# A change to a kernel

A Trainium2 kernel in Tile. Each change is traced through the code before it is run; then its result is given, and at the end why.

## The inputs

From the reference program:

~~~python
D_MODEL = 2048
BATCH = 1
SEQ = 512
DEPTH = 1
CONV_WIDTH = D_MODEL // 2
CONV_KERNEL = 31
ATTN_WIDTH = D_MODEL - CONV_WIDTH
N_HEADS = 16
HEAD_DIM = ATTN_WIDTH // N_HEADS
MIX_WIDTH = CONV_WIDTH + ATTN_WIDTH
DILATED_PATTERNS = ((128, 1), (512, 4), (2048, 16))
SPLITS = (CONV_WIDTH, CONV_WIDTH, CONV_WIDTH, ATTN_WIDTH, ATTN_WIDTH, ATTN_WIDTH, ATTN_WIDTH)
IN_WIDTH = sum(SPLITS)
SPLIT_POINTS = tuple(int(i) for i in np.cumsum(SPLITS)[:-1])
RMS_EPS = 1e-6
LN_EPS = 1e-5
MASK_VALUE = -1e30
kernel_name = "hybrid_conformer_conv_dilated_attn"
_drawn_inputs = setup_inputs
def setup_inputs(seed: int = 0) -> dict:
    key = jax.random.key(seed)
    ks = jax.random.split(key, 13)
    f32 = jnp.float32
    nrm = lambda k, shape, scale: jax.random.normal(k, shape, f32) * scale
    return {
        "x": nrm(ks[0], (BATCH, SEQ, D_MODEL), 1.0),
        "norm_g": 1.0 + nrm(ks[1], (DEPTH, D_MODEL), 0.02),
        "w_in": nrm(ks[2], (DEPTH, D_MODEL, IN_WIDTH), D_MODEL ** -0.5),
        "conv_w": nrm(ks[3], (DEPTH, CONV_KERNEL, CONV_WIDTH), CONV_KERNEL ** -0.5),
        "conv_b": nrm(ks[4], (DEPTH, CONV_WIDTH), 0.01),
        "conv_norm_g": 1.0 + nrm(ks[5], (DEPTH, CONV_WIDTH), 0.02),
        "conv_norm_b": nrm(ks[6], (DEPTH, CONV_WIDTH), 0.01),
        "conv_pw_w": nrm(ks[7], (DEPTH, CONV_WIDTH, CONV_WIDTH), CONV_WIDTH ** -0.5),
        "conv_pw_b": nrm(ks[8], (DEPTH, CONV_WIDTH), 0.01),
        "q_norm_g": 1.0 + nrm(ks[9], (DEPTH, HEAD_DIM), 0.02),
        "k_norm_g": 1.0 + nrm(ks[10], (DEPTH, HEAD_DIM), 0.02),
        "w_out": nrm(ks[11], (DEPTH, MIX_WIDTH, D_MODEL), MIX_WIDTH ** -0.5),
    }
def setup_inputs(seed=0):
    import zlib
    import numpy as np
    out = dict(_drawn_inputs(seed))
    spreads = {}
    factors = {'norm_g': 6.809,
     'conv_b': 36.335,
     'conv_norm_g': 33.959,
     'conv_norm_b': 64.0,
     'conv_pw_b': 52.396,
     'q_norm_g': 8.0,
     'k_norm_g': 8.0}
    for name, (base, spread) in spreads.items():
        noise = np.random.default_rng([zlib.crc32(name.encode()), seed]).standard_normal(out[name].shape)
        drawn = base * np.exp(spread * noise) if base else spread * noise
        out[name] = jnp.asarray(drawn.astype(out[name].dtype))
    for name, factor in factors.items():
        out[name] = (out[name] * factor).astype(out[name].dtype)
    return out
~~~

## The kernel

This version passes the check below. Parts that the changes do not touch are left out, as marked.

~~~python
import math
from contextlib import ExitStack
import numpy as np
import concourse.bass as bass
import concourse.tile as tile
from concourse import mybir
from concourse._compat import with_exitstack
F32 = mybir.dt.float32
R32 = mybir.dt.float32r
F16 = mybir.dt.float16
BF16 = mybir.dt.bfloat16
I32 = mybir.dt.int32
AF = mybir.ActivationFunctionType
OP = mybir.AluOpType
AX = mybir.AxisListType
P = 128
S = 512
D = 2048
C = 1024
KC = D // P
NT = S // P
TAPS = 31
DH = 64
RING = 8
PARTS = 4
FIRST = 2
SLOTS = 35
LP = 4
H = S // 2
WARM = 9
KU = 4
PERIOD = {0: 32, 1: 32}
PHASE = 2
START = 180
NORM_FROM = 37
PACE = 1230
RMS_EPS = 1e-6
LN_EPS = 1e-5
QK_SHIFT = 10
P_SHIFT = 14
V_SHIFT = 13
G_SHIFT = 8
TOP = 15
GROUPS = [("vg", 0), ("vg", 1), ("vg", 2), ("vg", 3), ("q", 0), ("k", 0), ("v", 0), ("bg", 0), ("q", 1), ("k", 1), ("v", 1),
          ("ag", 0), ("ag", 1), ("bg", 1), ("pw", 0), ("pw", 1)]
GROUPS += [(kind, g) for kind in ("wb", "wa") for g in range(4)]
OUT_K = {"wb": (2,), "wa": (3, 0, 1)}
SEVEN = (("vg", 3), ("q", 0), ("v", 0))
LAST_SEVEN = SEVEN[-1]
SUM_FROM = 58
SUM_STEP = 10
PACE_2 = 1480
MEASURE = 12
IN_W1 = [g for g in GROUPS if g[0] in ("vg", "q", "k", "v", "ag", "bg")]
def count_table():
    d = 384 + np.arange(P)[:, None] - np.arange(S)[None, :]
    n = np.zeros(d.shape)
    for window, step in ((128, 1), (512, 4), (2048, 16)):
        n += (d >= 0) & (d <= window) & (d % step == 0)
    return np.where(n > 0, np.log(np.maximum(n, 1.0)), -1e30).astype(np.float32)
class Weighed:
    def __init__(self, engine):
        self.engine, self.load = engine, 0.0
    def __getattr__(self, name):
        def call(out, src, *args, **kw):
            n = max(math.prod(a.shape[1:]) for a in (out, src) if hasattr(a, "shape"))
            self.load += (START if n >= H else START // 2) + n * 25 // 24
            return getattr(self.engine, name)(out, src, *args, **kw)
        return call
@with_exitstack
def layer(ctx: ExitStack, tc: tile.TileContext, xt, w1, w2, w3, g_in, conv_w, conv_b,
          ln_g, ln_b, pw_b, q_g, k_g, table, out):
    nc = tc.nc
    A, G, T = nc.scalar, nc.gpsimd, nc.tensor
    V = Weighed(nc.vector)
    pool = lambda name, bufs, **kw: ctx.enter_context(tc.tile_pool(name=name, bufs=bufs, **kw))
    PS = bass.MemoryType.PSUM
    const = pool("const", 1)
    raw_pool = pool("raw", RING)
    part_pool = pool("parts", PARTS)
    slots = pool("slots", SLOTS)
    tmp = pool("tmp", 4)
    small = pool("small", 4)
    wide = pool("wide", 8)
    att = pool("att", 4)
    lin_ps = pool("lin_ps", LP, space=PS)
    s_ps = pool("s_ps", 8 - LP, space=PS)
    ctx.enter_context(tc.manual_schedule())
    def slot(name):
        return slots.tile([P, S], F32, name=name, tag="slot")
    def wide_tile(name, shape, dt):
        return wide.tile(shape, dt, name=name, tag="wide")
    def temp(name, dt=F32, shape=None):
        return tmp.tile(shape or [P, S], dt, name=name, tag="tmp")
    def col(name, **kw):
        return small.tile([P, 1], F32, name=name, **kw)
    calendar = {}
    clock = [-1]
    def after(n, fn):
        calendar.setdefault(clock[0] + max(n, 1), []).append(fn)
    ones = const.tile([P, P], F32, name="ones")
    V.memset(ones, 1.0)
    ones16 = const.tile([P, P], BF16, name="ones16")
    V.memset(ones16, 1.0)
    gcol = const.tile([P, KC], F32, name="gcol")
    nc.scalar.dma_start(gcol, g_in)
    A.activation(small.tile([P, 1], F32, name="warm", bufs=1), ones[:, 0:1], AF.Copy)
    cw = const.tile([P, 8, TAPS], F32, name="cw")
    cb = const.tile([P, 8], F32, name="cb")
    lng = const.tile([P, 8], F32, name="lng")
    lnb = const.tile([P, 8], F32, name="lnb")
    pwb = const.tile([P, 8], F32, name="pwb")
    qg = const.tile([P, DH], F32, name="qg")
    kg = const.tile([P, DH], F32, name="kg")
    tab = const.tile([P, S], F32, name="tab")
    wz = const.tile([P, P], F16, name="wz")
    G.memset(wz, 0.0)
    wps = s_ps.tile([P, S], F32, name="ps_s")
    for _ in range(WARM):
        T.matmul(wps, wz, wz[:, None, :].to_broadcast([P, NT, P]), start=True, stop=True)
    half = const.tile([P, 1], F32, name="half")
# ... lines 122 to 124 left out
    ident = const.tile([P, P], F16, name="ident")
    V.tensor_scalar(ident, jp, 0.0, None, op0=OP.is_equal)
    def load_consts():
        for t, src in ((cw, conv_w), (cb, conv_b), (lng, ln_g), (lnb, ln_b), (pwb, pw_b), (tab, table)):
            nc.sync.dma_start(t, src)
        for t, src in ((qg, q_g), (kg, k_g)):
            nc.sync.dma_start(t, src.partition_broadcast(P))
    gmax = const.tile([P, 1], F32, name="gmax")
    ginv = const.tile([P, 1], F32, name="ginv")
    gp = qg
    sc = const.tile([P, 1], F32, name="sc")
    nsc = const.tile([P, 1], F32, name="nsc")
    def rsqrt(ap):
        G.tensor_tensor(ap, ap, half.to_broadcast(list(ap.shape)), op=OP.pow)
    def pow2_floor(ap):
        V.tensor_scalar(ap.bitcast(I32), ap.bitcast(I32), 0x7F800000, None, op0=OP.bitwise_and)
    def score_consts():
        V.tensor_mul(gp, qg, kg)
        V.tensor_reduce(gmax, gp, axis=AX.X, op=OP.max, apply_absolute_value=True)
        V.tensor_scalar(gmax, gmax, 1e-30, None, op0=OP.max)
        pow2_floor(gmax)
        V.reciprocal(ginv, gmax)
        V.tensor_scalar(gp, gp, ginv, None, op0=OP.mult)
        f = 2.0 ** (-2 * QK_SHIFT) * DH ** -0.5
        V.tensor_scalar(sc, gmax, f, None, op0=OP.mult)
        V.tensor_scalar(nsc, gmax, -f, None, op0=OP.mult)
        V.tensor_scalar(tab, tab, ginv, 1.0 / f, op0=OP.mult, op1=OP.mult)
    junk = const.tile([P, KU * S], mybir.dt.uint8, name="junk")
    def row_squares(src, acc, n, scale=1.0):
        with nc.allow_low_precision(reason="a bound"):
            A.activation(junk[:, :n], src, AF.Square, scale=scale, accum_out=acc)
    def bound(name, sums, done, top=TOP):
        bufs = 8 if name == "w" else 1
        scale = small.tile([P, 1], F32, name=f"{name}s", bufs=bufs)
        inv = small.tile([P, 1], F32, name=f"{name}i", bufs=bufs)
        n = sums.shape[-1]
        def sum_up():
            ps = s_ps.tile([P, S], F32, name="ps_s")
            T.matmul(ps[:, 0:n], ones16, sums, start=True, stop=True)
            V.tensor_reduce(scale, ps[:, 0:n], axis=AX.X, op=OP.add)
            G.tensor_scalar(scale, scale, 1e-30, 2.0 ** (-2 * top), op0=OP.max, op1=OP.mult)
            rsqrt(scale)
        def finish():
            pow2_floor(scale)
            V.reciprocal(inv, scale)
            done(scale, inv)
        after(2, sum_up)
        after(4, finish)
    gs = const.tile([P, KC], F32, name="gs")
    xinv = const.tile([P, 1], F32, name="xinv")
    def x_consts():
        gsq = small.tile([P, 1], BF16, name="gsq", bufs=1)
        row_squares(gcol, gsq, KC)
        def done(scale, inv):
            V.tensor_scalar(gs, gcol, scale, None, op0=OP.mult)
            V.tensor_copy(xinv, inv)
        after(2, lambda: bound("g", gsq, done, G_SHIFT))
    scales = {}
    def u_consts():
        usq = small.tile([P, 2], BF16, name="usq", bufs=1)
        row_squares(lng, usq[:, 0:1], 8, scale=33.0 * 2 ** 0.5)
        row_squares(lnb, usq[:, 1:2], 8, scale=2 ** 0.5)
        after(2, lambda: bound("u", usq, lambda s, i: scales.update(u=(s, i))))
    units = []
    for kind, g in GROUPS:
        if kind == "pw":
            units += [(w2, g, p, kind, g) for p in range(8 // KU)]
        elif kind in OUT_K:
# ... lines 193 to 200 left out
    raw, parts, sums, to_measure, wscale = {}, {}, {}, {}, {}
    def load(i, cuts=(0, KU)):
        if i < len(units):
            w, g, p = units[i][:3]
            raw[i] = raw_pool.tile([P, KU, S], F32, name="wf")
            for a, b in zip(cuts, cuts[1:]):
                load_part(i, a, b)
    def load_part(i, a, b):
        w, g, p = units[i][:3]
        nc.sync.dma_start(raw[i][:, a:b, :], w[g, :, p * KU + a:p * KU + b, :])
    def measure(i):
        if n_exact <= i < len(units):
# ... lines 213 to 215 left out
            if group not in sums:
                sums[group] = small.tile([P, len(mine)], BF16, name="wsum")
# ... lines 218 to 223 left out
    def exact_hi(n):
        i, k = divmod(n, KU)
        wt = parts[i, k] = part_pool.tile([P, 2, S], R32, name="wr", tag="part")
        A.activation(wt[:, 0], raw[i][:, k], AF.Copy)
    def exact_lo(n):
        i, k = divmod(n, KU)
        wt = parts[i, k]
        V.tensor_tensor(wt[:, 1], raw[i][:, k], wt[:, 0].bitcast(F32), op=OP.subtract)
        if k == KU - 1:
            raw.pop(i)
            load(i + RING)
            after(max(6, 32 - 3 * i - 5 * (8 - RING)), lambda: measure(i + RING))
    def split_hi(i):
        if i < n_plain:
            parts[i] = [part_pool.tile([P, KU, S], F16, name=n, tag="part") for n in ("wh", "wl")]
            A.activation(parts[i][0], raw[i], AF.Copy, scale=wscale[units[i][3:]][0])
    def of_next(i):
        return units[min(i + 4, len(units) - 1)][3:]
    def split_lo(i):
        if i < n_plain:
            wh, wl = parts[i]
            V.scalar_tensor_tensor(wl, raw.pop(i), wscale[units[i][3:]][0], wh, op0=OP.mult, op1=OP.subtract)
            load(i + RING)
            after(11 if of_next(i) in SEVEN else 9, lambda: measure(i + RING))
    def split16(src, scale, name):
        t = slots.tile([P, 2, S], F16, name=name, tag="slot")
        A.activation(t[:, 0, :], src, AF.Copy, scale=scale)
        after(1, lambda: V.scalar_tensor_tensor(t[:, 1, :], src, scale, t[:, 0, :], op0=OP.mult, op1=OP.subtract))
        return t[:, 0, :], t[:, 1, :]
    xr, xraw, x16 = {}, {}, {}
    xacc = slot("xacc")
    def fetch_x(k):
        xraw[k] = slot("x")
        nc.sync.dma_start(xraw[k], xt[k * P:(k + 1) * P, :])
    def split_x(k):
# ... lines 259 to 262 left out
        elif k < 8:
            t = att.tile([P, 2, S], R32, name="xr", tag="att")
            h, l = t[:, 0, :], t[:, 1, :]
        else:
            h, l = (slots.tile([P, S], R32, name=n, tag="slot") for n in ("hh", "hl"))
        g = gcol[:, k:k + 1]
        A.activation(h, x, AF.Copy, scale=g)
        V.scalar_tensor_tensor(l, x, g, h.bitcast(F32), op0=OP.mult, op1=OP.subtract)
        xr[k] = (h, l)
    def square_x(k):
        if k == 0:
            A.activation(xacc, xraw[k], AF.Square)
        else:
            t = temp("xsq")
            A.activation(t, xraw[k], AF.Square)
            V.tensor_tensor(xacc, xacc, t, op=OP.add)
    def norm_x(k):
        t = xn[k] = slot("xn")
        V.scalar_tensor_tensor(t, xraw.pop(k), gs[:, k:k + 1], rrow, op0=OP.mult, op1=OP.mult)
        n = slots.tile([P, 2, S], F16, name="x16", tag="slot")
        x16[k] = (n[:, 0, :], n[:, 1, :])
        after(1, lambda: A.activation(n[:, 0, :], t, AF.Copy))
        after(3, lambda: V.tensor_tensor(n[:, 1, :], t, n[:, 0, :], op=OP.subtract))
    xn, tx, tx_pair = {}, {}, []
    def sum_x(j):
# ... lines 288 to 291 left out
        if j % 2 == 0:
            tx_pair[:] = [p.tile([P, 2, 2, 2, H], F16, name="tx", tag=tag) for p, tag in ((wide, "wide"), (att, "att"))]
# ... lines 294 to 298 left out
        both = lambda t: t.rearrange("p (n t) -> p n t", n=2)
        def high():
            for t, s in zip(to, (t12, t34)):
                A.activation(t[:, :, 0], both(s), AF.Copy)
        def low():
            for t, s in zip(to, (t12, t34)):
                V.tensor_tensor(t[:, :, 1], both(s), t[:, :, 0], op=OP.subtract)
        after(1, high)
        after(2, low)
    rstd = const.tile([P, NT], F32, name="rstd")
    rrow = slot("rrow")
    def token_rsqrt(acc, n, eps, c, row):
        pt = s_ps.tile([P, S], F32, name="ps_s")
# ... lines 312 to 323 left out
        ps = s_ps.tile([P, S], F32, name="ps_s")
        for i, d in enumerate(diag):
            T.matmul(ps, ones.bitcast(R32), d, start=i == 0, stop=i == 1)
        A.activation(row, ps, AF.Copy)
    def tri(ps, a, b, first, last, more=False):
        (ah, al), (bh, bl) = a, b
        T.matmul(ps, ah, bh, start=first, stop=False, skip_group_check=more)
        T.matmul(ps, ah, bl, start=False, stop=False, skip_group_check=more)
        T.matmul(ps, al, bh, start=False, stop=last, skip_group_check=more)
    u, cv, bg, ag = {}, {}, {}, {}
    vs = {}
    oscale, glu, escale, agw = {}, {}, {}, {}
    def evac_scale(group):
        if group not in escale:
            other = {"pw": "u", "wa": "yab", "wb": "yb0"}.get(group[0])
            e = escale[group] = small.tile([P, 1], F32, name="esc")
            G.tensor_tensor(e, wscale[group][1], scales[other][1] if other else xinv, op=OP.mult)
        return escale[group]
# ... lines 342 to 346 left out
            def finish():
                V.tensor_mul(t, t, u.pop((i, 0)))
                u[i] = u.pop((i, 1))
# ... lines 350 to 367 left out
                V.scalar_tensor_tensor(t, ps, evac_scale(("vg", g)), glu.pop(i), op0=OP.mult, op1=OP.mult)
    def evac_gate(store, group, m, ps):
        if group == ("ag", 0):
            if m % 2 == 0:
                agw[m // 2] = wide_tile("ag2", [P, 2, S], F32)
            t = agw[m // 2][:, m % 2, :]
        else:
            t = slot("gate")
        A.activation(t, ps, AF.Silu, scale=evac_scale(group))
        store[4 * group[1] + m] = t
    by_block = lambda t: t.rearrange("p (b d) -> p b d", d=P)
    def turn_qk(to, t, src):
        nc.sync.dma_start(to[:, :, :, t * P:(t + 1) * P].rearrange("p d h t -> p (d h) t"),
                          src.rearrange("p d h t -> p (d h t)"), transpose=True)
    by_head = lambda t: t.rearrange("p (h d) -> p h d", d=DH)
    def norm_qk(store, z, sq, n, to):
        ss = small.tile([P, 8], F32, name="ss")
        got = {}
        def reduce():
            V.reduce_sum(ss, by_head(sq), axis=AX.X)
            f = 2.0 ** (-2 * QK_SHIFT)
            V.tensor_scalar(ss, ss, f / DH, f * RMS_EPS, op0=OP.mult, op1=OP.add)
            rsqrt(ss)
        def scale():
            V.tensor_mul(by_head(z), by_head(z), ss[:, :, None].to_broadcast([P, 8, DH]))
        def high():
            got["hl"] = temp("qhl", F16, [P, NT, 2, P])
            A.activation(got["hl"][:, :, 0], by_block(z), AF.Copy)
        def low():
            hl_t = got["hl"]
            V.tensor_tensor(hl_t[:, :, 1], by_block(z), hl_t[:, :, 0], op=OP.subtract)
            if store not in qk:
                qk[store] = [wide_tile("qk4", [P, 2, 2, S], F16) for _ in range(2)]
            to(qk[store], hl_t)
        for m, fn in zip(n, (reduce, scale, high, low)):
            after(m, fn)
    qk = {}
    def evac_qk(half_i, t, ps, is_k):
        r = evac_scale(("k" if is_k else "q", half_i))
        z = slot("z")
        sq = temp("sq")
        if is_k:
            V.scalar_tensor_tensor(by_head(z), by_head(ps), r, gp[:, None, :].to_broadcast([P, 8, DH]),
                                   op0=OP.mult, op1=OP.mult)
        else:
            A.activation(z, ps, AF.Copy, scale=r)
        A.activation(sq, ps, AF.Square, scale=r)
        n = [2, 6 + 4 * t, 7 + 4 * t, 9 + 4 * t]
        if is_k and ("v", half_i) in SEVEN:
            n = [4 + 5 * (t > 0), 10 + 2 * t + 2 * (t > 0), 11 + 2 * t + 2 * (t > 0), 13 + 2 * t + 2 * (t > 0)]
        norm_qk(("k" if is_k else "q", half_i), z, sq, n,
                lambda to, src: [turn_qk(to[x], t, src[:, 2 * x:2 * x + 2]) for x in range(2)])
    vscale = {}
    def begin_v(half_i):
        e = evac_scale(("v", half_i))
        osc = oscale[half_i] = small.tile([P, 1], F32, name="osc", bufs=2)
        G.tensor_scalar(osc, e, 2.0 ** (V_SHIFT - P_SHIFT), None, op0=OP.mult)
        vs[half_i] = [wide_tile("v2", [P, 2, 8, 2 * DH], F16) for _ in range(NT // 2)]
    def evac_v(half_i, t, ps):
        if t == 0:
            begin_v(half_i)
        to = vs[half_i][t // 2][:, t % 2]
        A.activation(to[:, :, :DH], by_head(ps), AF.Copy, scale=2.0 ** -V_SHIFT)
        after(2, lambda: V.scalar_tensor_tensor(to[:, :, DH:], by_head(ps), 2.0 ** -V_SHIFT, to[:, :, :DH],
                                                op0=OP.mult, op1=OP.subtract))
    u16 = {}
    def conv():
        for i0 in range(0, 8, 2):
            while i0 + 1 not in u:
                yield 1
            for i in (i0, i0 + 1):
                cv[i] = slot("cv")
                A.activation(cv[i], u[i], AF.Identity, scale=cw[:, i, TAPS - 1:TAPS], bias=cb[:, i:i + 1])
            yield 2
            for j in range(TAPS - 2, -1, -1):
                d = TAPS - 1 - j
                for i in (i0, i0 + 1):
                    V.scalar_tensor_tensor(cv[i][:, d:], u[i][:, :S - d], cw[:, i, j:j + 1], cv[i][:, d:],
                                           op0=OP.mult, op1=OP.add)
                    yield 0
            u.pop(i0), u.pop(i0 + 1)
            if i0 == 0:
                acc = slot("lnacc")
                V.tensor_add(acc, cv[0], cv[1])
            elif i0 < 6:
                for i in (i0, i0 + 1):
                    V.tensor_add(acc, acc, cv[i])
                    yield 0
        wait[1] = True
        for i in (6, 7):
            V.tensor_add(acc, acc, cv[i])
        yield 3
        while any(0 <= clock[0] - n < 8 for n in at_pair.values()):
            yield 1
        mean = s_ps.tile([P, S], F32, name="ps_s")
        T.matmul(mean, ones, acc, start=True, stop=True)
        yield 1
        mean_sb = temp("mean")
        A.activation(mean_sb, mean, AF.Copy, scale=1.0 / C)
        acc = None
        yield 2
        acc2 = slot("lnacc2")
        squares = []
# ... lines 471 to 486 left out
        c = small.tile([P, NT], F32, name="lncol")
# ... lines 488 to 503 left out
    WIDTH = [P * (i + 1) for i in range(NT)]
    FROM = [sum(WIDTH[:i]) for i in range(NT)]
    ALL = sum(WIDTH)
    def put_y(part, i, y):
        whole, n, at = ("b0", 4, i) if part == "b0" else ("ab", 12, i + 8 * (part == "b1"))
        if whole not in ysum:
            ysum[whole] = small.tile([P, n], BF16, name=f"ysum{whole}", bufs=1)
# ... lines 511 to 513 left out
            def done(s, v):
                scales["yb0"] = (s, v)
                for k in range(n):
                    after(1 + 2 * k, lambda k=k: y16.update({k + 8: split16(yf["b0"].pop(k), s, "y16")}))
# ... lines 518 to 533 left out
        def rest():
            V.tensor_add(t2, b22, t1)
            V.tensor_sub(t4, b21, t2)
# ... lines 537 to 539 left out
    def y_parts(s, v):
        scales["yab"] = (s, v)
        place = {}
        def block(name, k):
            with_ = {"b11": "t4", "b21": "t1", "t3": "t2", "t4c": "t3c", "t2c": "t1c"}.get(name)
            if name == "b22":
                if k % 2 == 0:
                    place["b22", k // 2] = slots.tile([P, 2, 2, H], F16, name="y16", tag="slot")
                t = place["b22", k // 2][:, k % 2]
            elif with_:
                place[with_, k] = slots.tile([P, 2, 2, H], F16, name="y16", tag="slot")
# ... lines 551 to 557 left out
        def plain(k):
            t = slots.tile([P, 2, S], F16, name="y16", tag="slot")
            src = yf["b1"].pop(k)
            y16[12 + k] = (t[:, 0], t[:, 1])
            for b, f in ((1, 0), (2, H)):
                if k >= 2 or b == 1:
                    tparts[f"b{k // 2 + 1}{b}c", k % 2] = (t[:, 0, f:f + H], t[:, 1, f:f + H])
            A.activation(t[:, 0], src, AF.Copy, scale=s)
            after(1, lambda: V.scalar_tensor_tensor(t[:, 1], src, s, t[:, 0], op0=OP.mult, op1=OP.subtract))
        n = 1
        for name in ("b11", None, "t4", "b21", "t1", "t3", "t2", "b22", "t4c", "t3c", "t2c", "t1c"):
            for k in range(2 if name and name[-1] == "c" else 4):
                after(n, lambda name=name, k=k: block(name, k) if name else plain(k))
                n += 1
    def gate_o(i):
        if i in ob and i in bg:
            y = bg.pop(i)
            V.scalar_tensor_tensor(y, ob.pop(i), oscale[i // 4], y, op0=OP.mult, op1=OP.mult)
            put_y(f"b{i // 4}", i % 4, y)
    def two_heads(pair):
        hf, p4 = divmod(pair, 4)
        halves = (slice(0, DH), slice(DH, P))
        st = [small.tile([P, 4 * NT], F32, name=f"st{a}") for a in range(2)]
        top, neg, total, root = ([t[:, j * NT:(j + 1) * NT] for t in st] for j in range(4))
        x = [att.tile([P, ALL], F32, name="sx", tag="att") for _ in range(2)]
        got = {}
        def scores(tiles):
            ps = {}
            for group in tiles:
                for a in range(2):
                    bank = s_ps.tile([P, S], F32, name="ps_s")
                    for n, i in enumerate(group):
                        f = sum(WIDTH[j] for j in group[:n])
                        ps[i, a] = bank[:, f:f + WIDTH[i]]
            order = [i for group in tiles for i in group]
            for i in order:
                w = WIDTH[i]
                for n, (q, k) in enumerate(((0, 0), (0, 1), (1, 0))):
                    for a, rows in enumerate(halves):
                        T.matmul(ps[i, a], qk["q", hf][p4 // 2][rows, p4 % 2, q, i * P:w],
                                 qk["k", hf][p4 // 2][rows, p4 % 2, k, :w], start=n == 0, stop=n == 2)
            for i in order:
                w = WIDTH[i]
                for a in range(2):
                    V.tensor_tensor_reduce(x[a][:, FROM[i]:FROM[i] + w], ps[i, a], tab[:, S - w:], scale=1.0, scalar=-3e38,
                                           op0=OP.add, op1=OP.max, accum_out=top[a][:, i:i + 1])
        def shift(a):
            V.tensor_scalar(neg[a], top[a], nsc, None, op0=OP.mult)
        def exps(a, i):
            xi = x[a][:, FROM[i]:FROM[i] + WIDTH[i]]
            A.activation(xi, xi, AF.Exp, scale=sc, bias=neg[a][:, i:i + 1], accum_out=total[a][:, i:i + 1])
        def roots(a):
            V.tensor_scalar(total[a], total[a], 2.0 ** -P_SHIFT, None, op0=OP.mult)
            V.reciprocal(root[a], total[a])
        def high(a, i):
            if i == 0:
                got["p", a] = att.tile([P, 2 * ALL], F16, name="hl", tag="att")
            xi = x[a][:, FROM[i]:FROM[i] + WIDTH[i]]
            hi, r = got["p", a][:, FROM[i]:FROM[i] + WIDTH[i]], root[a][:, i:i + 1]
            A.activation(hi, xi, AF.Copy, scale=r)
        def low(a, i):
            hi, lo = (got["p", a][:, f + FROM[i]:f + FROM[i] + WIDTH[i]] for f in (0, ALL))
            V.scalar_tensor_tensor(lo, x[a][:, FROM[i]:FROM[i] + WIDTH[i]], root[a][:, i:i + 1], hi,
                                   op0=OP.mult, op1=OP.subtract)
        def turn(a):
            got["t", a] = att.tile([P, 2 * ALL // P, P], F16, name="pt", tag="att")
            nc.sync.dma_start(got["t", a], got["p", a], transpose=True)
        def values():
            got["o"] = po = s_ps.tile([P, S], F32, name="ps_o", tag="ps_s")
            for i in range(NT):
                for j in range(i + 1):
                    for n, (vp, pp) in enumerate(((0, 0), (1, 0), (0, 1))):
                        for a, rows in enumerate(halves):
                            T.matmul(po[rows, i * P:(i + 1) * P],
                                     vs[hf][j // 2][:, j % 2, 2 * p4 + a, vp * DH:(vp + 1) * DH],
                                     got["t", a][:, pp * (ALL // P) + FROM[i] // P + j, :],
                                     start=j == n == 0, stop=j == i and n == 2)
        def put():
            if pair in bg:
                ob[pair] = got["o"]
            else:
                ob[pair] = slot("opair")
                A.activation(ob[pair], got["o"], AF.Copy)
            gate_o(pair)
        plan = [(0, lambda: scores(((3,),))), (3, lambda: scores(((0, 2), (1,))))]
        for a, e in ((0, 7), (1, 11)):
            h = (13, 18)[a]
            plan += [(6, lambda a=a: shift(a)), (e + 4, lambda a=a: roots(a)), (h + 6, lambda a=a: turn(a))]
            for i in range(NT):
                plan += [(e, lambda a=a, i=i: exps(a, i))]
                plan += [(h + i // 2, lambda a=a, i=i: high(a, i)), (h + 3 + i // 2, lambda a=a, i=i: low(a, i))]
        return plan, values, put
    at_pair, to_come = {}, {}
    def end_pair(pair):
        for fn in to_come.pop(pair, ()):
            fn()
    def attention(hf):
        start = max(clock[0] + 28, max(at_pair.values(), default=0) + PERIOD[0])
        start += (PHASE - start) % 8
        for p4 in range(4):
            at_pair[4 * hf + p4] = start + p4 * PERIOD[hf]
            def begin(pair=4 * hf + p4):
                end_pair(pair - 1)
                plan, values, put = two_heads(pair)
                to_come[pair] = values, put
                for n, fn in plan:
                    if n == 0:
                        fn()
                    else:
                        after(n, fn)
                after(PERIOD[hf], lambda: end_pair(pair))
            after(at_pair[4 * hf + p4] - clock[0], begin)
    def evac(group, m, ps):
        kind, g = group
        i = 4 * g + m
        if kind == "vg":
            evac_vg(g, m, ps)
        elif kind == "bg":
            evac_gate(bg, group, m, ps)
            after(1, lambda: gate_o(i))
        elif kind == "ag":
            evac_gate(ag, group, m, ps)
        elif kind in "qk":
            evac_qk(g, m, ps, kind == "k")
        elif kind == "v":
            evac_v(g, m, ps)
        elif kind == "pw":
            t = temp("ya")
            V.tensor_scalar(t, ps, evac_scale(group), pwb[:, i:i + 1], op0=OP.mult, op1=OP.add)
            y = ag.pop(i)
            def gate():
                V.tensor_mul(y, y, t)
                put_y("a", i, y)
            after(1, gate)
        elif kind == "wb":
            r = res[i // 2][:, i % 2]
            V.scalar_tensor_tensor(r, ps, evac_scale(group), r, op0=OP.mult, op1=OP.add)
    res = {}
    rows_of = lambda t, j: t[2 * j * P:2 * (j + 1) * P].rearrange("(m p) t -> p m t", p=P)
    def fetch_res(j):
        if j < 6:
            res[j] = wide_tile("res", [P, 2, S], F32)
        else:
            res[j] = att.tile([P, 2, S], F32, name="res", tag="att")
        nc.sync.dma_start(res[j], rows_of(xt, j))
    convolution = conv()
    wait = [0, False]
    def run_conv():
        pace = PACE_2 if 0 < min(at_pair.values(), default=0) <= clock[0] else PACE
        V.load = min(max(V.load - pace, -pace), 4 * pace)
        wait[0] -= 1
        while (V.load < 0 or wait[1]) and wait[0] <= 0:
            n = next(convolution, 1)
            if n:
                wait[0] = n
    banks = {}
    def exact_matmuls(n):
# ... lines 715 to 717 left out
        group = units[i][3:]
# ... lines 719 to 722 left out
        for m, a, b in terms[6 * second:][:6]:
            if k == 0 and a == b == 0:
                banks[group, m] = lin_ps.tile([P, S], F32, name="ps_l")
# ... lines 726 to 729 left out
    def slot_matmuls(i, m, half_i):
        kind, g = group = units[i][3:]
        first_u, last_u = i == of_group[group][0], i == of_group[group][-1]
        if first_u and half_i == 0:
            banks[group, m] = lin_ps.tile([P, S], F32, name="ps_l")
# ... lines 735 to 748 left out
    LENGTH = (22, 21, 21, 21)
    BEGIN = [8 * n_plain + sum(LENGTH[:g]) for g in range(5)]
    SUMS = {"s3": ("a11", "a21"), "s2": ("a21", "a22"), "s4": ("a22", "a12")}
    PLACE = {"s1": "a11", "s3": "a21", "s2": "a22", "s4": "a12"}
    wparts, plain_w, last, negative = {}, [], [], {}
    split = [set() for _ in range(4)]
    def seven_parts(g):
        if g == 4:
            return []
        of = of_group["wa", g]
        def block(name):
            b = PLACE.get(name[:2] if name[0] == "s" else "", name[:3])
            t = raw[of[0]][:, 2 * (b[2] == "2"):][:, :2] if name[-1] == "c" else raw[of[1 if b[2] == "1" else 2]]
            return t[:, :, H * (b[1] == "2"):][:, :, :H]
        def add(name):
            c = name[2:]
            if name[:2] == "s1":
                V.tensor_tensor(block("a11" + c), block("a22" + c), block("a11" + c), op=OP.subtract)
            elif c and g == 2:
                x, to = SUMS[name[:2]]
                V.tensor_tensor(block(to + c), block(to + c), block(x + c), op=OP.add)
            else:
                x, to = SUMS[name[:2]]
                nc.gpsimd.dma_start(block(to + c), block(x + c), accum_op=OP.add)
        done = split[g]
        def hi(name):
            if name[-1] == "c":
                t = slots.tile([P, 2, 2, H], F16, name="wsc", tag="slot")
            else:
                t = part_pool.tile([P, 2, KU, H], F16, name="ws", tag="part")
            wparts[g, name] = t
            A.activation(t[:, 0], block(name), AF.Copy, scale=wscale["wa", g][0])
        def lo(name):
            t = wparts[g, name]
            V.scalar_tensor_tensor(t[:, 1], block(name), wscale["wa", g][0], t[:, 0], op0=OP.mult, op1=OP.subtract)
            done.add(name)
            if done >= {"s1", "s3"} and of[1] in raw:
                free(of[1])
            if done >= {"s2", "s4"} and of[2] in raw:
                free(of[2])
            if done >= {"s1c", "s2c", "s3c", "s4c"}:
                free(of[0])
        def free(i):
            raw.pop(i)
            if i + RING < len(units):
                load(i + RING)
                after(9, lambda: measure(i + RING))
        def plain_hi():
            if not plain_w:
                plain_w.extend(att.tile([P, KU, S], F16, name=n, tag="att") for n in ("wh", "wl"))
            A.activation(plain_w[0], raw[of[0]], AF.Copy, scale=wscale["wa", g][0])
        def plain_lo():
            V.scalar_tensor_tensor(plain_w[1], raw[of[0]], wscale["wa", g][0], plain_w[0], op0=OP.mult, op1=OP.subtract)
            free(of[0])
# ... lines 803 to 809 left out
        plan = []
# ... lines 811 to 813 left out
        plan = [(n, lambda name=name, fn=fn: fn(name)) for n, name, fn in plan + adds]
        return plan if g else [(-8, plain_hi), (-6, plain_lo)] + plan
    def both_scales(g):
        if g not in negative:
            e = evac_scale(("wa", g))
            ne = small.tile([P, 1], F32, name="nesc")
            G.tensor_scalar(ne, e, -1.0, None, op0=OP.mult)
            negative[g] = e, ne
        return negative[g]
    def seven_products(g):
        e, ne = both_scales(g)
        bank = lambda pool, name: pool.tile([P, 2, H], F32, name=name, tag=name)
        ps, got = {}, {}
# ... lines 827 to 835 left out
        def spot(name, m):
            if name not in ps:
                pool, tag = (s_ps, "ps_s") if name in ("x", "z") + ("p6",) * (g > 0) else (lin_ps, "ps_l")
                ps[name] = [pool.tile([P, 2, H], F32, name=tag, tag=tag) for _ in range(3 if (g, name) == (3, "z") else 1)]
            if len(ps[name]) == 1:
                return ((ps[name][0][:, m], slice(0, H)),)
            return tuple((t[:, 0, :to - f], slice(f, to)) for t, (mt, f, to) in zip(ps[name], LAST_3) if mt == m)
# ... lines 843 to 857 left out
        def into(block, name, scale=e):
            V.scalar_tensor_tensor(r[block], ps[name][0], scale, r[block], op0=OP.mult, op1=OP.add)
        def add(block, t, op=OP.add):
            V.tensor_tensor(r[block], r[block], t, op=op)
        def store(block, m=slice(0, 2), f=0, to=H, queue=nc.sync):
            a, b = (int(c) - 1 for c in block)
            queue.dma_start(rows_of(out, 2 * g + a)[:, m, b * H + f:b * H + to], r[block][:, m, f:to])
        def alone():
            s = got["s"] = temp("p1", shape=[P, 2, H])
            A.activation(s, ps["p1"][0], AF.Copy, scale=e)
        def less(t, name, minus):
            V.scalar_tensor_tensor(t, ps[name][0], e, minus, op0=OP.mult, op1=OP.subtract)
        def both():
            q = got["s"]
            less(q, "p6", q)
            h = temp("p67", shape=[P, 2, H])
            V.scalar_tensor_tensor(h, ps["p7"][0], e, q, op0=OP.mult, op1=OP.add)
            add("12", q, OP.subtract)
            for block in ("22", "21"):
                add(block, h)
                if g == 0 or block == "21":
                    store(block)
        def end(m, f, to, queue=nc.sync):
            for t, tokens in spot("z", m):
                if tokens.start == f and tokens.stop == to:
                    o = r["12"][:, m, tokens]
                    V.scalar_tensor_tensor(o, t, e, o, op0=OP.mult, op1=OP.add)
            store("12", slice(m, m + 1), f, to, queue)
        def final():
            into("12", "z")
            store("12")
# ... lines 889 to 910 left out
    IN_SUMS = {"s1": ("a22", "a21"), "s2": ("a21", "a11"), "s4": ("a11", "a12")}
    IN_PLACE = {"s1": "a21", "s2": "a11", "s3": "a21", "s4": "a12"}
    ORDER = (("A", "a11", "b11"), ("C", "a12", "b21"), ("B", "s1", "t1"), ("A", "s2", "t2"), ("D", "a22", "t4"),
             ("A", "s3", "t3"), ("B", "s4", "b22"))
    def input_products(i0):
        kind, g = group = units[i0][3:]
        by_token = kind in ("q", "k", "v")
        weights, bank, got, done, free = {}, {}, {}, set(), set()
        e = {}
        def block(name, pair):
            b = IN_PLACE.get(name, name)
            return raw[i0 + 2 * pair + (b[2] == "2")][:, :, H * (b[1] == "2"):][:, :, :H]
        def add(name, pair):
            if name == "s3":
                V.tensor_tensor(block("a21", pair), block("a11", pair), block("a22", pair), op=OP.subtract)
            else:
                x, to = IN_SUMS[name]
                nc.gpsimd.dma_start(block(to, pair), block(x, pair), accum_op=OP.add)
        def hi(name, pair):
            t = weights[name, pair] = part_pool.tile([P, 2, KU, H], F16, name="ws", tag="part")
            A.activation(t[:, 0], block(name, pair), AF.Copy, scale=wscale[group][0])
        def lo(name, pair):
            t = weights[name, pair]
            V.scalar_tensor_tensor(t[:, 1], block(name, pair), wscale[group][0], t[:, 0], op0=OP.mult, op1=OP.subtract)
            done.add((name, pair))
            for j in range(4):
                mine = ("s4", "a22") if j % 2 else ("s2", "s3")
                if all((n, j // 2) in done for n in mine) and all(m in free for m in range(j)) and j not in free:
                    free.add(j)
                    raw.pop(i0 + j)
                    load(i0 + j + RING)
                    after(MEASURE + (0, -1, 2, 3)[j], lambda j=j: measure(i0 + j + RING))
        def x_part(name, pair, k):
            if name[0] == "t":
                n = int(name[1]) - 1
                t = tx[4 * pair + k][n // 2][:, n % 2]
                return t[:, 0], t[:, 1]
            f = H * (name[2] == "2")
            return [t[:, f:f + H] for t in x16[8 * pair + 4 * (name[1] == "2") + k]]
        def product(n, pair, m):
            to, w, x = ORDER[n]
            if to not in bank:
                bank[to] = lin_ps.tile([P, 2, H], F32, name="ps_l", tag="ps_l")
            ps, ms = bank[to][:, m], slice(m * P, (m + 1) * P)
            opens = n == [o[0] for o in ORDER].index(to)
            for k in range(KU):
# ... lines 957 to 960 left out
                else:
                    tri(ps, [t[:, j, k, ms] for j in range(2)], xs, first, last_, not opens)
        def scales_of():
            if kind == "v":
                e.update(p=2.0 ** -V_SHIFT, n=-2.0 ** -V_SHIFT)
                return
            p = evac_scale(group)
            n = small.tile([P, 1], F32, name="nesc")
            G.tensor_scalar(n, p, -1.0, None, op0=OP.mult)
            e.update(p=p, n=n)
        flat = lambda name: bank[name].rearrange("p m t -> p (m t)")
        def copy(to, name, by="p"):
            got[to] = slot("cb")
            A.activation(got[to], flat(name), AF.Copy, scale=e[by])
        def joint(to, name, other, by="p"):
            got[to] = got.pop(other)
            V.scalar_tensor_tensor(got[to], flat(name), e[by], got[to], op0=OP.mult, op1=OP.add)
            bank.pop(name)
        def fourth():
            p5 = got.pop("p5")
            got["22"] = got.pop("nw")
            V.tensor_tensor(got["22"], got["22"], p5, op=OP.subtract)
        count = [0]
        def out(name):
            x, z = (int(c) - 1 for c in name)
# ... lines 986 to 988 left out
            count[0] += 1
            if kind == "vg":
                i = 2 * g + x
                A.activation(pair[:, 0], pair[:, 0], AF.Sigmoid)
                if i not in u_part:
                    u_part[i] = slot("u")
                def mul():
                    V.tensor_mul(u_part[i][:, z * H:(z + 1) * H], pair[:, 1], pair[:, 0])
                    halves[i] = halves.get(i, 0) + 1
                    if halves[i] == 2:
                        u[i] = u_part.pop(i)
                after(1, mul)
            elif kind == "v":
                if n == 0:
                    begin_v(g)
                to = vs[g][z][:, :, 4 * x:4 * x + 4]
                src = t.rearrange("p (m h d) -> p m h d", m=2, d=DH)
                A.activation(to[:, :, :, :DH], src, AF.Copy)
                after(2, lambda: V.tensor_tensor(to[:, :, :, DH:], src, to[:, :, :, :DH], op=OP.subtract))
            else:
                sq = temp("sq")
                A.activation(sq, t, AF.Square)
                if kind == "k":
                    V.tensor_mul(by_head(t), by_head(t), gp[:, None, :].to_broadcast([P, 8, DH]))
                def to(store, src):
                    for m in range(2):
                        turn_qk(store[x], 2 * z + m, src[:, 2 * m:2 * m + 2])
                norm_qk(group, t, sq, (2, 5, 6, 8), to)
        plan = [(2, scales_of), (4, lambda: copy("p1", "A")), (8, lambda: joint("11", "C", "p1")),
                (17 if kind == "v" else 9, lambda: out("11")), (12, lambda: copy("p5", "B")), (16, lambda: copy("u2", "A")),
                (20, lambda: (copy("u", "D", "n"), bank.pop("D"))), (24, lambda: copy("nw", "A", "n")), (24, lambda: joint("21", "A", "u", "n")),
                (25, fourth), (25, lambda: out("21")), (26, lambda: out("22")), (28, lambda: joint("12", "B", "u2")),
                (29, lambda: out("12"))]
# ... lines 1022 to 1031 left out
                    def matmuls(n=n, pair=pair, m=m):
                        product(n, pair, m)
                    plan.append((4 * n + 2 * pair + m, matmuls))
        return plan
    u_part, halves = {}, {}
    for i in range(4):
        raw[i] = raw_pool.tile([P, KU, S], F32, name="wf")
# ... lines 1039 to 1055 left out
    def startup(n):
# ... lines 1057 to 1063 left out
        if n == 0:
# ... lines 1065 to 1071 left out
            for m in (32, 33, 36):
                after(m, lambda: next(g, None))
            for m, fn in ((21, x_consts), (40, score_consts), (37, u_consts)):
                after(m, fn)
# ... lines 1076 to 1079 left out
    def due_now():
        return [fn for n in sorted(n for n in calendar if n <= clock[0]) for fn in calendar.pop(n)]
    for i in range(n_plain):
        kind, g = group = units[i][3:]
        if group in SEVEN:
            if i == of_group[group][0]:
                plan = ahead.pop(i) + later
                later = []
                n_next = i + 4
                if units[n_next][3:] in SEVEN:
                    ahead[n_next] = input_products(n_next)
                    plan += [(n + 28, fn) for n, fn in ahead[n_next] if n < 0]
# ... lines 1092 to 1138 left out
        for n, (m, hf) in enumerate(order):
# ... lines 1140 to 1152 left out
        plan = seven_parts(g) + [(n + LENGTH[g], fn) for n, fn in seven_parts(g + 1)] + seven_products(g)
# ... lines 1154 to 1165 left out
_INS = ["xt", "w1", "w2", "w3", "g_in", "conv_w", "conv_b", "ln_g", "ln_b", "pw_b", "q_g", "k_g", "table"]
def kernel(x, norm_g, w_in, conv_w, conv_b, conv_norm_g, conv_norm_b, conv_pw_w, conv_pw_b,
# ... lines 1168 to 1180 left out
    of = {"q": q, "k": k, "v": v, "ag": a_gate, "bg": b_gate}
    order += [of[kind][:, (lo, hi)[g]] for kind, g in IN_W1 if kind != "vg"]
    tiled = lambda ws: c(np.stack([w.reshape(-1, P, S).transpose(1, 0, 2) for w in ws]))
    halves = lambda w, n: [w[:, i * S:(i + 1) * S] for i in range(n)]
# ... lines 1185 to 1200 left out
    args = [nc.dram_tensor(f"{n}_dram", arrays[n].shape, F32, kind="ExternalInput").ap() for n in _INS]
    args.append(nc.dram_tensor("out_dram", (D, S), F32, kind="ExternalOutput").ap())
# ... lines 1203 to 1207 left out
~~~

## The check

Each version is built for the chip and then run in the instruction-level simulator with its race detector on. The run must end, and the outputs must be finite and agree with the reference within bounds. A version can fail by a data race, a semaphore race, a deadlock, NaN or inf, wrong values, a read of memory that it has not written, or a refusal by the build. The simulator fills memory that was never written with NaN and refuses most reads of bytes that still belong to an earlier tile. Tile gives a tile its slot at its first write; tiles of one tag take their slots in the order in which the code first writes them, while other ready work may be reordered; a deadlock over slots is found when the kernel is built. The race detector takes semaphore waits and drains, with what follows from them, as order. Queue order serves between TensorE's matmuls and transposes, except in the row-tile case below; on another engine it does not order a compute instruction's write after an earlier compute instruction's read, whatever the distance. It also counts as data races, when nothing orders them, two engines on one PSUM bank and 32-partition quadrant, reads included; two matmuls from different row tiles of one tiling mode into one bank and quadrant; and two Pool instructions in which different Q7 cores both read or both write the same 16 partitions, the cores being counted from each operand's start partition. A wait on an engine's compute instruction covers its earlier compute instructions. Most reads of SBUF or PSUM bytes last written under another tensor's name are refused, padding included.

## Change 1, to the kernel above

~~~diff
--- before.py
+++ after.py
@@ -24,15 +24,19 @@
 RING = 8
 PARTS = 4
 FIRST = 2
-SLOTS = 35
+SLOTS = 33
 LP = 4
 H = S // 2
 WARM = 9
 KU = 4
-PERIOD = {0: 32, 1: 32}
+PERIOD = 28
 PHASE = 2
 START = 180
 NORM_FROM = 37
+BY_SUMS = {2: 13, 4: 13, 6: 13}
+STEP = 3
+SUMS_FROM = 70
+SLOW = (("q", 0),)
 PACE = 1230
 RMS_EPS = 1e-6
 LN_EPS = 1e-5
@@ -41,11 +45,11 @@
 V_SHIFT = 13
 G_SHIFT = 8
 TOP = 15
-GROUPS = [("vg", 0), ("vg", 1), ("vg", 2), ("vg", 3), ("q", 0), ("k", 0), ("v", 0), ("bg", 0), ("q", 1), ("k", 1), ("v", 1),
+GROUPS = [("vg", 0), ("vg", 1), ("vg", 2), ("vg", 3), ("q", 0), ("k", 0), ("bg", 0), ("v", 0), ("q", 1), ("k", 1), ("v", 1),
           ("ag", 0), ("ag", 1), ("bg", 1), ("pw", 0), ("pw", 1)]
 GROUPS += [(kind, g) for kind in ("wb", "wa") for g in range(4)]
 OUT_K = {"wb": (2,), "wa": (3, 0, 1)}
-SEVEN = (("vg", 3), ("q", 0), ("v", 0))
+SEVEN = (("vg", 3), ("q", 0), ("bg", 0), ("v", 0))
 LAST_SEVEN = SEVEN[-1]
 SUM_FROM = 58
 SUM_STEP = 10
@@ -79,6 +83,8 @@
     raw_pool = pool("raw", RING)
     part_pool = pool("parts", PARTS)
     slots = pool("slots", SLOTS)
+    taps = pool("taps", 2)
+    scratch = pool("scratch", 6, space=bass.MemoryType.DRAM)
     tmp = pool("tmp", 4)
     small = pool("small", 4)
     wide = pool("wide", 8)
@@ -413,7 +419,7 @@
             A.activation(z, ps, AF.Copy, scale=r)
         A.activation(sq, ps, AF.Square, scale=r)
         n = [2, 6 + 4 * t, 7 + 4 * t, 9 + 4 * t]
-        if is_k and ("v", half_i) in SEVEN:
+        if is_k and half_i == 0:
             n = [4 + 5 * (t > 0), 10 + 2 * t + 2 * (t > 0), 11 + 2 * t + 2 * (t > 0), 13 + 2 * t + 2 * (t > 0)]
         norm_qk(("k" if is_k else "q", half_i), z, sq, n,
                 lambda to, src: [turn_qk(to[x], t, src[:, 2 * x:2 * x + 2]) for x in range(2)])
@@ -431,16 +437,43 @@
         after(2, lambda: V.scalar_tensor_tensor(to[:, :, DH:], by_head(ps), 2.0 ** -V_SHIFT, to[:, :, :DH],
                                                 op0=OP.mult, op1=OP.subtract))
     u16 = {}
+    far_sums = {}
+    def tap_sums():
+        for i0, count in BY_SUMS.items():
+            while i0 + 1 not in u:
+                yield 1
+            for i in (i0, i0 + 1):
+                far_sums[i, "at"] = scratch.tile([P, S], F32, name="far")
+            for d in range(count + 1):
+                for i in (i0, i0 + 1):
+                    t = taps.tile([P, S], F32, name="tap")
+                    scale = cw[:, i, TAPS - 1 - d:TAPS - d]
+                    if d == 0:
+                        A.activation(t, u[i], AF.Identity, scale=scale, bias=cb[:, i:i + 1])
+                    else:
+                        A.activation(t[:, d:], u[i][:, :S - d], AF.Copy, scale=scale)
+                    after(1, lambda: nc.gpsimd.dma_start(far_sums[i, "at"][:, d:], t[:, d:],
+                                                         **({"accum_op": OP.add} if d else {})))
+                    yield STEP
+                    while at_group[0] in SLOW:
+                        yield 1
+            far_sums[i0] = far_sums[i0 + 1] = clock[0] + 6
     def conv():
         for i0 in range(0, 8, 2):
             while i0 + 1 not in u:
                 yield 1
+            far = BY_SUMS.get(i0, 0)
+            while far and far_sums.get(i0 + 1, 10 ** 9) > clock[0]:
+                yield 1
             for i in (i0, i0 + 1):
                 cv[i] = slot("cv")
-                A.activation(cv[i], u[i], AF.Identity, scale=cw[:, i, TAPS - 1:TAPS], bias=cb[:, i:i + 1])
-            yield 2
-            for j in range(TAPS - 2, -1, -1):
-                d = TAPS - 1 - j
+                if far:
+                    nc.sync.dma_start(cv[i], far_sums.pop((i, "at")))
+                else:
+                    A.activation(cv[i], u[i], AF.Identity, scale=cw[:, i, TAPS - 1:TAPS], bias=cb[:, i:i + 1])
+            yield 4 if far else 2
+            for d in range(1 + far, TAPS):
+                j = TAPS - 1 - d
                 for i in (i0, i0 + 1):
                     V.scalar_tensor_tensor(cv[i][:, d:], u[i][:, :S - d], cw[:, i, j:j + 1], cv[i][:, d:],
                                            op0=OP.mult, op1=OP.add)
@@ -640,22 +673,22 @@
                 A.activation(ob[pair], got["o"], AF.Copy)
             gate_o(pair)
         plan = [(0, lambda: scores(((3,),))), (3, lambda: scores(((0, 2), (1,))))]
-        for a, e in ((0, 7), (1, 11)):
-            h = (13, 18)[a]
-            plan += [(6, lambda a=a: shift(a)), (e + 4, lambda a=a: roots(a)), (h + 6, lambda a=a: turn(a))]
+        for a, e in ((0, 7), (1, 10)):
+            h = (11, 15)[a]
+            plan += [(6, lambda a=a: shift(a)), (e + 3, lambda a=a: roots(a)), (h + 5, lambda a=a: turn(a))]
             for i in range(NT):
                 plan += [(e, lambda a=a, i=i: exps(a, i))]
-                plan += [(h + i // 2, lambda a=a, i=i: high(a, i)), (h + 3 + i // 2, lambda a=a, i=i: low(a, i))]
+                plan += [(h + i // 2, lambda a=a, i=i: high(a, i)), (h + 2 + i // 2, lambda a=a, i=i: low(a, i))]
         return plan, values, put
     at_pair, to_come = {}, {}
     def end_pair(pair):
         for fn in to_come.pop(pair, ()):
             fn()
     def attention(hf):
-        start = max(clock[0] + 28, max(at_pair.values(), default=0) + PERIOD[0])
+        start = max(clock[0] + (28 if hf else 60), max(at_pair.values(), default=0) + PERIOD)
         start += (PHASE - start) % 8
         for p4 in range(4):
-            at_pair[4 * hf + p4] = start + p4 * PERIOD[hf]
+            at_pair[4 * hf + p4] = start + p4 * PERIOD
             def begin(pair=4 * hf + p4):
                 end_pair(pair - 1)
                 plan, values, put = two_heads(pair)
@@ -665,7 +698,7 @@
                         fn()
                     else:
                         after(n, fn)
-                after(PERIOD[hf], lambda: end_pair(pair))
+                after(PERIOD, lambda: end_pair(pair))
             after(at_pair[4 * hf + p4] - clock[0], begin)
     def evac(group, m, ps):
         kind, g = group
@@ -700,9 +733,12 @@
         else:
             res[j] = att.tile([P, 2, S], F32, name="res", tag="att")
         nc.sync.dma_start(res[j], rows_of(xt, j))
-    convolution = conv()
-    wait = [0, False]
+    convolution, sums_of_taps = conv(), tap_sums()
+    wait = [0, False, SUMS_FROM]
+    at_group = [None]
     def run_conv():
+        if clock[0] >= wait[2]:
+            wait[2] = clock[0] + next(sums_of_taps, 10 ** 9)
         pace = PACE_2 if 0 < min(at_pair.values(), default=0) <= clock[0] else PACE
         V.load = min(max(V.load - pace, -pace), 4 * pace)
         wait[0] -= 1
@@ -970,7 +1006,7 @@
             e.update(p=p, n=n)
         flat = lambda name: bank[name].rearrange("p m t -> p (m t)")
         def copy(to, name, by="p"):
-            got[to] = slot("cb")
+            got[to] = temp("cb") if to == "p5" and kind in ("bg", "v") else slot("cb")
             A.activation(got[to], flat(name), AF.Copy, scale=e[by])
         def joint(to, name, other, by="p"):
             got[to] = got.pop(other)
@@ -998,6 +1034,16 @@
                     if halves[i] == 2:
                         u[i] = u_part.pop(i)
                 after(1, mul)
+            elif kind == "bg":
+                for m in range(2):
+                    i = 4 * g + 2 * x + m
+                    if ("bg", i) not in u_part:
+                        u_part["bg", i] = slot("gate")
+                    A.activation(u_part["bg", i][:, z * H:(z + 1) * H], pair[:, m], AF.Silu)
+                    halves["bg", i] = halves.get(("bg", i), 0) + 1
+                    if halves["bg", i] == 2:
+                        bg[i] = u_part.pop(("bg", i))
+                        after(1, lambda i=i: gate_o(i))
             elif kind == "v":
                 if n == 0:
                     begin_v(g)
@@ -1080,7 +1126,7 @@
     def due_now():
         return [fn for n in sorted(n for n in calendar if n <= clock[0]) for fn in calendar.pop(n)]
     for i in range(n_plain):
-        kind, g = group = units[i][3:]
+        kind, g = group = at_group[0] = units[i][3:]
         if group in SEVEN:
             if i == of_group[group][0]:
                 plan = ahead.pop(i) + later
~~~

### Trace

**Step 1. The hunks.**
- Constants: `SLOTS` 35 to 33, `PERIOD` becomes 28, and `BY_SUMS`, `STEP`, `SUMS_FROM`, `SLOW` are new.
- `GROUPS`: `("bg", 0)` now precedes `("v", 0)`, and `bg` joins `SEVEN`.
- Pools: `taps` (2 SBUF tiles) and `scratch` (6 DRAM tiles).
- `evac_qk`: the k delays now depend on `half_i == 0`.
- `tap_sums`: new generator. ScalarE writes `tap`, a Pool-queue DMA writes or accumulates into `far`.
- `conv`: for i0 = 2, 4, 6, `cv` is loaded from `far` and the tap loop starts later.
- `two_heads`: shorter delays. `attention`: start +60 for half 0, period 28.
- `run_conv`: drives the second generator. `at_group` records the group.
- `input_products`: `p5` uses the `tmp` tag for bg and v. `out` gains a `bg` branch.

**Step 2. Space.** `slots` loses 2 tiles of 512 × 4 = 2048 bytes, so 4096 bytes per partition. `taps` adds 2 × 2048 = 4096. The net is 0 in SBUF. `cb` in `tmp` is [P, S] F32, 2048 bytes, as the other temps. `scratch` is DRAM, and it needs i = 2..7, six tiles for six buffers.

**Step 3. Does the deferred lambda capture the wrong `i`, `d`, `t`?** `after(1, lambda: nc.gpsimd.dma_start(far_sums[i, "at"][:, d:], t[:, d:], ...` reads generator locals late. The generator then executes `yield STEP`, and `wait[2] = clock[0] + next(...)` keeps it suspended for 3 clocks. The lambda is filed at clock + 1. First trip: issued at 70, fired at 71 with i=2, d=0; resumed at 73 with i=3. Last trip of the pair: i=3, d=13 fires one clock later, while the generator is still in that yield. The order of due work and `run_conv` inside a clock does not matter with a gap of two. The values are right provided that due work is taken each clock; the clock loop itself is left out.

**Step 4. Tap arithmetic.** For d=0 the slice is `cw[:, i, 30:31]` plus the bias. For d=13 it is `17:18`, with `t[:, 13:]` from `u[i][:, :499]`. The DMA moves only `[:, d:]`, so the unwritten head of `tap` is never read. `conv` goes on with `range(1 + far, TAPS)`, d = 14..30, j = 16..0. All 31 taps occur once. For i0 = 0, far = 0 and d = 1..30, as before.

**Step 5. Are the accumulations ordered?** The d=0 transfer writes all of `far`, a plain write without `accum_op`. The thirteen following ones read and write it. The Trainium skill's DMA page says an accumulate loses a write that lands between its read and its write, and that queue order is no order. `scratch` is a Tile pool, so overlapping accesses under one tile are write-after-write dependences with semaphores. `nc.sync.dma_start(cv[i], far_sums.pop((i, "at")))` is a read-after-write on the same tile. The accumulate is issued from GpSimd, which the same page requires. Ordered.

**Step 6. Does `conv` reach the tile too early, or pop `u` too early?** The `while far and far_sums.get(i0 + 1, 10 ** 9) > clock[0]` line holds it. `far_sums[i0 + 1]` is set only after the last yield, thus after the last DMA was traced. `u.pop(i0)` comes after that, so `u[i]` remains for `tap_sums`.

**Step 7. `while i0 + 1 not in u` for i0 = 6.** In vg 3, `out("21")` at 25 and `out("22")` at 26 complete u[7]; u[6] needs `out("12")` at 29. A start between them would raise a KeyError. Two earlier pairs take 28 × 3 = 84 clocks each, so i0=6 starts no earlier than 70 + 168 = 238. Taking 8 clocks a unit, vg 3 starts near 96. The window is long past.

**Step 8. The bg branch.** `out` computes i = 4g + 2x + m. The weight block takes its output columns from the first digit, `H * (b[1] == "2")`, so x selects two blocks of 128 columns and m one of them; z selects the tokens. `got` is already scaled by `evac_scale`, so Silu without a scale is right. Both halves are written before `bg[i]` is set. `gate_o` waits for `ob`; `oscale` comes from `begin_v`, before any pair ends.

**Step 9. `att` tiles with the new delays.** Pair at 0: two `sx`. hl0 at 11; the last `low` of a=0 at 11+2+1 = 14. hl1 at 15: x1, hl0, hl1 live. pt0 at 16: x1, hl0, hl1, pt0, four. x1 ends at 18, pt1 at 20. At 28 `end_pair` traces `values` before the new `sx` pair: pt0, pt1 and two new tiles, four. `roots` at 10 and 13 follow `exps` at 7 and 10 and precede `high` at 11 and 15. Four buffers suffice.

**Step 10. `wide` at v.** Four tiles are `tx`, two q, two k: eight. v2 is first written at 17. The wide half of `tx` holds t1 and t2, last used at n=3, clocks 12 to 15. Two become free in time.

**Step 11. `tmp` with p5.** p5 lives from 12 to 25. In bg it meets qhl tiles of k; a k tile's sq lasts until its reduce at 4 or 9 clocks, and qhl lasts two. Three buffers remain. The exact evacuation clocks are left out, so the overlap cannot be closed completely.

**Step 12. Slots.** In v: x16 16, `u` plus finished `cv` 8, `lnacc` 1, gates 4, which is 29. The cb tiles add u2, u and nw, giving 32. A conv pair in progress adds two more `cv`, which would be 34 against 33. With the q 0 pause, pair 2 is ready near 193 and its conv of 17 × 2 operations should end before v's late copies. Pair 4 would start near 277, while q 1's four z tiles come near 288: 31 + 4 = 35 if all overlap. A shortage alone is not a deadlock, since a slot returns once its last reader runs; it becomes one when each release needs the waiting instruction or work behind it. The clock loop and `slot_matmuls` are left out, so this stays open. It corrects the ease of step 11: slots are the tighter resource.

**Step 13. `taps` cycle.** The third `tap` write is traced at +6, the first DMA at +1. The releaser is always earlier in program order, so ScalarE can only be delayed.

**Step 14. Weighing.** No certain fault was found. The riskiest new access is the accumulate chain into `far`, closed by Tile's dependences on the `scratch` tile and by the `far_sums.get` gate. The residual danger is a build deadlock over 33 slots. The forecast is a pass, with a deadlock as the alternative.

Verdict before the run: it passes the check (chance of passing: 62 in 100).

### Result

The version deadlocked.

~~~text
DeadlockException: Deadlock detected!
Tile wf_3442 (needed by I-3443, InstDMACopy from kernel.py::216) is waiting for a slot of tag 'wf' (without tag= or offset=, a tile's tag is its name) of pool 'raw' (bufs=8); all of that tag's slots are held by wf_2249, wf_2332, wf_2423, wf_2504, wf_2959, wf_3024, wf_3026, wf_3060.
Tile gate_3117 (needed by I-3118, InstActivation from kernel.py::1042) is waiting for a slot of tag 'slot' of pool 'slots' (bufs=33); all of that tag's slots are held by cb_2956, cb_3021, cb_3095, cv_1240, cv_1242, cv_3079, cv_3081, gate_2832, gate_2834, gate_3115, lnacc_3077, u_1310, u_1360, u_1518, u_1787, u_967, u_988, x16_1007, x16_1030, x16_647, x16_674, x16_709, x16_737, x16_759, x16_779, x16_802, x16_822, x16_846, x16_871, x16_895, x16_921, x16_945, x16_972.
If the tiles on a line above must be live at the same time, raise bufs= for their tag or give some of them another tag.
  line 1249, in kernel: with tile.TileContext(nc) as tc:
~~~

## Trying a fix

Step 12 named this shortage. The `slot` line lists 33 holders: 16 `x16`, 6 `u`, 4 `cv`, `lnacc_3077`, 3 `cb` and 3 `gate`; `gate_3117` of the Silu is the 34th. The holders' own releases follow it on ScalarE. The repair must supply that slot, and spare `q` 1, whose four `z` make 35.

~~~diff
--- before.py
+++ after.py
@@ -25,5 +25,5 @@
 PARTS = 4
 FIRST = 2
-SLOTS = 33
+SLOTS = 34
 LP = 4
 H = S // 2
@@ -84,5 +84,5 @@
     part_pool = pool("parts", PARTS)
     slots = pool("slots", SLOTS)
-    taps = pool("taps", 2)
+    taps = pool("taps", 1)
     scratch = pool("scratch", 6, space=bass.MemoryType.DRAM)
     tmp = pool("tmp", 4)
@@ -480,11 +480,9 @@
                     yield 0
             u.pop(i0), u.pop(i0 + 1)
-            if i0 == 0:
-                acc = slot("lnacc")
-                V.tensor_add(acc, cv[0], cv[1])
-            elif i0 < 6:
-                for i in (i0, i0 + 1):
-                    V.tensor_add(acc, acc, cv[i])
-                    yield 0
+        acc = slot("lnacc")
+        V.tensor_add(acc, cv[0], cv[1])
+        for i in range(2, 6):
+            V.tensor_add(acc, acc, cv[i])
+            yield 0
         wait[1] = True
         for i in (6, 7):
~~~

`lnacc` now takes its slot only after the last `u.pop`, with the additions in the same order. The peaks become 33 in bg and v, and 34 in q 1, against 34 slots. The added 2048 bytes come from the second `tap` buffer, so the space total is unchanged; a tap then waits for a DMA traced earlier, which closes no cycle. Left-out evacuation clocks may hide a shortage in `tmp` or `wide`, or a later slot peak. Chance of passing: 62 in 100.

The patched version passed the check.

The run confirms that the build now orders the kernel and the outputs agree; it was not run on a chip. The patch cures the shortage. It gives up one slot of the cut, the second `tap` buffer's overlap and the early `lnacc` additions; no hunk was tested alone. "The holders' own releases follow it on ScalarE" is false as a whole: VectorE taps read the `u` tiles last, and TensorE reads `x16`. "Step 12 named this shortage" is right only about the tag: that step counted v and `q` 1, and the run stopped in bg. The overlap in `q` 1 was guessed from left-out lines.

## Why change 1 failed

A slot returns only after its tile's last reader, so a shortage becomes a deadlock when each release needs the waiting instruction or work behind it. Here the block for "21" is read last by the very Silu that waits. The `x16` tiles are still needed by v, and pair 2's `u` tiles need taps traced later. ScalarE likely holds up the weight splits, and through them VectorE and the raw tiles.

Before the change bg took no `cb`, v met no gates, and `SLOTS` was 35.

On a chip. The build stops while the instructions are being ordered, so no program exists and nothing reaches a chip.

The trace in hindsight. Step 12 went wrong. It opened with "In v: x16 16" and added up v, then q 1, but never bg, the group that the change had newly put into `SEVEN` ahead of v. Step 8 read the bg branch for its indices, its scale and the completion of its halves, and did not count its two `slot("gate")` calls for x = 1 while three `cb` are live.

Step 12 also assumed that pair 2 "should end before v's late copies". It took pair 2's readiness near 193 from the tap sums without asking when pair 0 ends. The ids put pair 2's `cv` tiles just before the last `cb` of bg.

The step had the right test, a releaser behind work on the blocked engine, but did not apply it to the Silu. Its own totals of 34 and 35 did not move the verdict off a pass.

To carry over. When a change cuts a tag's buffers or gives another group a path that takes them, add up that tag's live tiles at each output of that group, with a convolution pair starting there. Where the sum exceeds the buffers, check whether every holder can be freed only by the waiting instruction or by work behind it.
